# A change to a kernel

A Trainium2 kernel in raw Bass. Each change is traced through the code before it is run; then its result is given, and at the end why.

## The inputs

From the reference program:

~~~python
D_MODEL = 1024
BATCH = 1
SEQ = 256
DEPTH = 2
N_A_LAYERS = DEPTH // 2
N_B_LAYERS = DEPTH - N_A_LAYERS
N_SUBLAYERS = 3
GLA_HEADS = 4
GLA_DK = D_MODEL // 2 // GLA_HEADS
GLA_DV = D_MODEL // GLA_HEADS
GLA_GATE_RANK = 16
GLA_TAU = 16.0
GLA_CHUNK = 64
MLA_HEADS = 8
QK_NOPE = 128
QK_ROPE = 64
V_HEAD = 128
KV_LORA = 256
Q_LORA = 384
ROPE_THETA = 10000.0
Q_BLOCK = 128
D_FF = 2816
EPS = 1e-6
MAX_POS_OFFSET = 1024
N_MIXERS = 2
N_CONV_LAYERS = (DEPTH + N_MIXERS - 1) // N_MIXERS
N_ATTN_LAYERS = DEPTH // N_MIXERS
CONV_WIDTH = 3
ATT_HEADS = 8
ATT_HEAD_DIM = D_MODEL // (2 * ATT_HEADS)
PEER_HEADS = 8
PEER_KEYS = 128
PEER_N_EXPERTS = PEER_KEYS * PEER_KEYS
PEER_TOPK = 16
PEER_QK_DIM = 256
PEER_HALF = PEER_QK_DIM // 2
PEER_CHUNK = 128
DEEPNORM_ALPHA = (2.0 * DEPTH) ** 0.25
DEEPNORM_BETA = (8.0 * DEPTH) ** -0.25
LN_EPS = 1e-5
_drawn_inputs = setup_inputs
def setup_inputs(seed=0):
    out = dict(first_inputs(seed))
    for name, value in second_inputs(seed + 1).items():
        if name != "x":
            out[name + "_2"] = value
    return out
def setup_inputs(seed=0):
    import zlib
    import numpy as np
    out = dict(_drawn_inputs(seed))
    spreads = {}
    factors = {'kv_cond_b': 6.726, 'mla_g_q': 3.668, 'attn_subln_g_2': 22.784}
    for name, (base, spread) in spreads.items():
        noise = np.random.default_rng([zlib.crc32(name.encode()), seed]).standard_normal(out[name].shape)
        drawn = base * np.exp(spread * noise) if base else spread * noise
        out[name] = __import__('jax').numpy.asarray(drawn.astype(out[name].dtype))
    for name, factor in factors.items():
        out[name] = (out[name] * factor).astype(out[name].dtype)
    return out
~~~

## The kernel

This version passes the check below. Parts that the changes do not touch are left out, as marked.

~~~python
from contextlib import ExitStack
import numpy as np
import concourse.bass as bass
from concourse import mybir
F32 = mybir.dt.float32
I32 = mybir.dt.int32
U32 = mybir.dt.uint32
ALU = mybir.AluOpType
ACT = mybir.ActivationFunctionType
AX = mybir.AxisListType.X
P = 128
T = 256
TB = T // P
D = 1024
KD = D // P
HALF = 512
FF = 2816
FT = FF // P
# ... lines 19 to 22 left out
MH, NOPE, ROPE, VH, KVL, QL = 8, 128, 64, 128, 256, 384
THETA = 10000.0
AH, ADH = 8, 64
# ... lines 26 to 33 left out
MRING = 2
PAIRS = 8
# ... lines 36 to 42 stand in the diff
TURN_UNIT = (12, 15, 16, 17)
# ... lines 44 to 51 left out
class Turn:
    def __init__(self):
        self.n = 0
    def next(self, k=1):
        self.n += k
        return self.n
class Stage:
    def __init__(self, n, kind, which, unit, load, mod):
        self.n, self.kind, self.which = n, kind, which
        self.u, self.w, self.m = unit, load, mod
        self.mods = 2 * MOD_ROWS.get(kind, 3)
def plan(upto):
    stages, u, w, m = [], 0, 0, 0
    for n, (kind, which) in enumerate(STAGES[:upto]):
# ... lines 66 to 71 left out
    stages = plan(upto)
    with ExitStack() as ctx:
        _program(nc, ctx, a, out, stages)
def _program(nc, ctx, a, out, stages):
    def sb(name, shape, dt=F32):
        return ctx.enter_context(nc.sbuf_tensor(name, shape, dt))
    def sem(name):
        return ctx.enter_context(nc.semaphore(name))
    ring = sb("ring", [P, RING, 4096])
    mring = sb("mring", [P, MRING, 4, HALF])
    macc = sb("macc", [P, 2, HALF])
    brow = sb("brow", [P, 2, HALF])
    M = sb("M", [P, 2, 3, D])
    x = sb("x", [P, TB, D])
    h = sb("h", [P, TB, D])
    hT = sb("hT", [P, KD, T])
    arena = sb("arena", [P, ARENA])
    ident = sb("ident", [P, P])
    ones = sb("ones", [P, P])
    cvec = sb("cvec", [P, 2, KD])
    cact = sb("cact", [P, 2, KD])
# ... lines 93 to 114 left out
    actT = view(0, FT, T)
# ... lines 116 to 145 left out
    c_gb, c_gc, c_z = view(0, KD, T), view(2048, KD, T), view(4096, KD, T + 2)
    c_w = view(6288, 24)
    M_at = arena[:, 6400:9472].rearrange("p (v n) -> p v n", v=3)
    M_p1 = arena[:, 9472:12544].rearrange("p (v n) -> p v n", v=3)
# ... lines 150 to 161 left out
    p_diag = sb("p_diag", [P, PAIRS, P])
    gains = sb("gains", [P, KVL + QL + 2 * ADH])
# ... lines 164 to 170 left out
    s_e = gains[:, 320:384].rearrange("p (s n) -> p s n", s=2)
    s_sum = gains[:, 384:386]
# ... lines 173 to 180 stand in the diff
    psW = [ctx.enter_context(nc.psum_tensor(f"psW{i}", [P, HALF], F32)) for i in range(3)]
    psM = ctx.enter_context(nc.psum_tensor("psM", [P, HALF], F32))
# ... lines 183 to 185 left out
    m_loaded = [sem(f"m_loaded{i}") for i in range(MRING)]
    m_used = sem("m_used")
    b_loaded = [sem(f"b_loaded{i}") for i in range(2)]
    g_loaded = [sem(f"g_loaded{i}") for i in range(2)]
    ln_loaded = sem("ln_loaded")
    conv_ln_loaded = sem("conv_ln_loaded")
# ... lines 192 to 196 left out
    m_reduced = sem("m_reduced")
    m_stored = sem("m_stored")
    unit_full = sem("unit_full")
    unit_stored = sem("unit_stored")
    x_ready = sem("x_ready")
    h_ready = sem("h_ready")
# ... lines 203 to 205 left out
    cact_ready = sem("cact_ready")
# ... lines 207 to 213 left out
    pool_step = sem("pool_step")
# ... lines 215 to 225 stand in the diff
    d_stored = sem("d_stored")
# ... lines 227 to 238 left out
    diag_ready = sem("diag_ready")
# ... lines 240 to 245 stand in the diff
        return pair(s)[:, 0:D]
# ... lines 247 to 250 left out
    def slot(i, k, n):
        return ring[:, i % RING, 0:k * n].rearrange("p (k n) -> p k n", k=k)
# ... lines 253 to 302 left out
    landed, so_far = [], [0] * RING
# ... lines 304 to 307 left out
    def x_count(n):
        return TB * (1 + sum(s.kind != "kv" for s in stages[:n]))
    def h_count(n):
        return TB * sum(2 if s.kind == "gla" else 1 for s in stages[:n])
# ... lines 312 to 316 left out
    def output_done(eng, st, b):
        if b == 0:
            eng.wait_ge(first_ready, sum(s.kind != "kv" for s in stages[:st.n + 1]))
        else:
            eng.wait_ge(w_used, outputs[st.w + LOADS[st.kind] - 1])
    def mod_source(st):
# ... lines 323 to 325 left out
        if n < 7:
            layer, s = (0, n) if n < 3 else (1, n - 4)
            return (a["cond_w"][layer][:, 3 * D * s:3 * D * (s + 1)],
# ... lines 329 to 356 stand in the diff
    def first_row(n):
        return ring[:, n, 0:8 * HALF].rearrange("p (k n) -> p k n", k=8)
    def first_weights(eng, n):
        w = mod_source(stages[0])[0].rearrange("(p k) n -> p k n", p=P)
        eng.dma_start(first_row(n), w[:, :, HALF * n:HALF * (n + 1)]).then_inc(first_loaded[n], 16)
# ... lines 362 to 401 stand in the diff
        def fill(i):
            if i >= RING:
                slot_free(sp, i - RING)
            for d, s in loads[i][0]:
                sp.dma_start(d, s).then_inc(w_loaded[i % RING], 16)
        for i, name in enumerate(("c", "c_2")):
            sp.dma_start(cvec[:, i, :], a[name].rearrange("o (p k) -> p (o k)", p=P)).then_inc(c_loaded, 16)
        first_weights(sp, 1)
        first_weights(sp, 2)
        sp.dma_start(x[:], a["x"].rearrange("o (b p) n -> p (o b) n", p=P)).then_inc(x_loaded, 16)
# ... lines 412 to 425 left out
        sp.dma_start(cw24[:], a["conv_w_2"].rearrange("o w (k p) -> (o w k) p", p=P)).then_inc(misc_loaded, 16)
        def keys(which):
            sp.dma_start(t_sk, a["peer_sub_keys_2"][which].rearrange("s n d -> n s d")).then_inc(keys_loaded, 16)
        sp.wait_ge(first_used, 1)
        fill(1)
        for i in (2, 3):
            sp.wait_ge(first_summed, i - 1)
            fill(i)
        for st in stages:
            for j in range(RING if st.n == 0 else 0, LOADS[st.kind]):
                fill(st.w + j)
# ... lines 437 to 449 stand in the diff
                bb, cc = divmod(n - 2, CHUNKS)
                if CHUNK_UNIT[cc] is None:
                    sp.wait_ge(o_used, 4 * bb + cc - 11)
                else:
                    sp.wait_ge(a_full, FIRST_UNITS + BLOCK_UNITS * bb + CHUNK_UNIT[cc] + 1)
# ... lines 455 to 461 stand in the diff
                    sp.wait_ge(x_done, 2 * b + 1)
                    norm_rows(sp, 9, ln_loaded)
                if c == 18:
                    sp.wait_ge(x_done, 2 * b + 2)
                    norm_rows(sp, 8 if b == 0 else 10, ln_loaded)
                chunk(b, c)
                if b == 0 and c == 1:
                    sp.wait_ge(a_full, KEYS_UNIT + 1)
# ... lines 470 to 476 left out
        rows = a["peer_uv_2"].rearrange("l e n -> (l e) n")
# ... lines 478 to 490 left out
    def _(pool):
        chain = Turn()
        def link(ins):
            ins.then_inc(pool_step, 1)
# ... lines 495 to 501 stand in the diff
        pool.memset(ones[:], 1.0)
        pool.memset(eps6, EPS)
        pool.memset(eps5, LN_EPS)
        link(pool.affine_select(out=ident[:], in_=ident[:], compare_op=ALU.not_equal, fill=1.0, base=0,
                                pattern=[[-1, P]], channel_multiplier=1))
        link(pool.memset(tri[:], 1.0))
        link(pool.affine_select(out=tri[:], in_=tri[:], compare_op=ALU.is_ge, fill=0.0, base=0,
                                pattern=[[1, P]], channel_multiplier=-1))
# ... lines 510 to 512 left out
        link(pool.affine_select(out=dist[:], in_=dist[:], compare_op=ALU.is_ge, fill=-NEG, base=P,
# ... lines 514 to 555 stand in the diff
        t_h, t_att, t_turned = Turn(), Turn(), Turn()
# ... lines 557 to 561 left out
            pe.wait_ge(unit_stored, u + 1)
# ... lines 563 to 584 stand in the diff
                for i in range(MRING):
# ... lines 586 to 588 left out
                    ins.then_inc(m_used, 1)
# ... lines 590 to 594 left out
            else:
                pe.wait_ge(first_summed, n - 1)
                pe.matmul(psM[:], ones[:], macc[:, n % 2, :], start=True, stop=False)
# ... lines 598 to 606 stand in the diff
# ... lines 607 to 632 left out
        def by_weights(u, w, rhs, kd, tiles, c0=0):
            for t in range(0, tiles, 2):
                ps = open_unit(u)
                for j in range(2):
                    for k in range(kd):
                        ins = pe.matmul(ps[:, j * T:(j + 1) * T], w[:, k, c0 + (t + j) * P:c0 + (t + j + 1) * P],
                                        rhs[:, k, :], start=(k == 0), stop=(k == kd - 1))
                ins.then_inc(unit_full, 1)
                u += 1
            return u
        def by_tokens(u, w, lhs, kd, n):
# ... lines 644 to 650 stand in the diff
                for f in range(2):
# ... lines 652 to 659 stand in the diff
                for b in range(TB):
# ... lines 661 to 670 stand in the diff
                        arrived(i + k // 4)
                    ins = rows_of(k, b)
                    if b == 0 and k == kt - 1:
# ... lines 674 to 679 stand in the diff
            w = slot(st.w, KD, HALF)
            for b in range(TB):
# ... lines 682 to 688 stand in the diff
                w = slot(i, KD, HALF)
                for c in range(2):
                    ps = open_unit(u)
                    for part in range(2):
                        for k in range(KD):
                            ins = pe.matmul(ps[:, part * T:(part + 1) * T],
                                            w[:, k, part * 256 + c * P:part * 256 + (c + 1) * P], hT[:, k, :],
# ... lines 696 to 706 stand in the diff
# ... lines 707 to 718 left out
            for j in range(4):
# ... lines 720 to 724 left out
                if j == 0:
                    have(st.u + 5)
                    for b in range(TB):
                        ps = open_unit(u)
# ... lines 729 to 735 stand in the diff
# ... lines 736 to 742 left out
# ... lines 743 to 749 stand in the diff
# ... lines 750 to 773 left out
            for b in range(TB):
                for g in range(2):
# ... lines 776 to 788 left out
# ... lines 789 to 795 stand in the diff
            u = st.u
            arrived(i)
            for b in range(TB):
                u = turn_block(u, b)
# ... lines 800 to 806 stand in the diff
                    pe.transpose(ps[:, j * P:(j + 1) * P], kv_c[:, b, j * P:(j + 1) * P], ident[:])
# ... lines 808 to 819 stand in the diff
            arrived(i)
            for b in range(TB):
# ... lines 822 to 828 stand in the diff
# ... lines 829 to 832 left out
# ... lines 833 to 842 stand in the diff
# ... lines 843 to 877 left out
            for s, (b, g) in enumerate(steps):
# ... lines 879 to 881 left out
                turn(u, s, b)
# ... lines 883 to 889 stand in the diff
# ... lines 890 to 894 left out
            u = block_by_weights(u, slot(i, KD, HALF), 0)
# ... lines 896 to 908 stand in the diff
# ... lines 909 to 916 left out
        def turn_a(src, b):
            pe.wait_ge(h_ready, t_h.next())
# ... lines 919 to 1140 left out
        for st in stages[:-1]:
# ... lines 1142 to 1144 left out
    def _(act):
        t_step, t_in, t_var = Turn(), Turn(), Turn()
        def link(ins):
            ins.then_inc(act_step, 1)
            act.wait_ge(act_step, t_step.next())
# ... lines 1150 to 1209 left out
        def store_a(dst, src, scale=1.0):
# ... lines 1211 to 1388 left out
        def x_roots(st, b):
            if st.n < 7:
                act.wait_ge(x_ready, x_count(st.n) - TB + b + 1)
# ... lines 1392 to 1397 left out
        for st in stages[:-1]:
            table[st.kind](st)
# ... lines 1400 to 1407 stand in the diff
        tail()
    @block.vector
    def _(dve):
        t_step, t_act, t_root = Turn(), Turn(), Turn()
        def link(ins):
            ins.then_inc(dve_step, 1)
            dve.wait_ge(dve_step, t_step.next())
# ... lines 1415 to 1417 left out
        def store(u, dst, src):
            full(u)
            dve.tensor_copy(dst, src).then_inc(unit_stored, 1)
# ... lines 1421 to 1473 stand in the diff
                u = store(u, hT[:, 4 * g:4 * g + 4, b * P:(b + 1) * P], ps)
            return u
        def store_turned(u):
            for b in range(TB):
# ... lines 1478 to 1484 stand in the diff
                link(dve.reciprocal(roots[:, b:b + 1], roots[:, b:b + 1]))
                link(dve.scalar_tensor_tensor(h[:, b, :], x[:, b, :], roots[:, b:b + 1], M[:, par, 1, :],
                                              ALU.mult, ALU.mult))
            else:
                dve.wait_ge(x_ready, x_count(st.n) - TB + b + 1)
                link(dve.tensor_tensor(h[:, b, :], x[:, b, :], M[:, par, 1, :], ALU.mult))
# ... lines 1491 to 1497 stand in the diff
                link(dve.scalar_tensor_tensor(h[:, b, :], psF[:, b, :], roots[:, b:b + 1], M[:, par, 2, :],
                                              ALU.mult, ALU.mult))
                dve.tensor_tensor(x[:, b, :], x[:, b, :], h[:, b, :], ALU.add).then_inc(x_ready, 1)
# ... lines 1501 to 1503 left out
            normalise(b, 0).then_inc(x_ready, 1)
# ... lines 1505 to 1510 left out
        def normalise(b, loaded):
# ... lines 1512 to 1517 left out
            else:
                dve.wait_ge(conv_ln_loaded, 32)
            link(dve.tensor_tensor(x[:, b, :], x[:, b, :], ln[:, 0, :], ALU.mult))
            return dve.tensor_tensor(x[:, b, :], x[:, b, :], ln[:, 1, :], ALU.add)
        def ffn(st):
            u = st.u + 2
            sgb = sg.rearrange("p s (c t) -> p s c t", c=2)
            for b in range(TB):
                if b:
                    u = store_block(u, 1)
                ps = full(u)[:, T:2 * T].rearrange("p (c t) -> p c t", c=2)
# ... lines 1529 to 1553 stand in the diff
# ... lines 1554 to 1556 left out
            for j in range(4):
                dst = g_v if j < 2 else g_r
# ... lines 1559 to 1563 left out
                if j == 1:
                    for b in range(TB):
                        from_act()
                        link(dve.scalar_tensor_tensor(g_la[:, b, :], g_la[:, b, :], 0.0, g_tmp[:, b, :],
# ... lines 1568 to 1580 stand in the diff
# ... lines 1581 to 1609 left out
            for b in range(TB):
# ... lines 1611 to 1613 left out
                                                   ALU.mult, ALU.mult)
# ... lines 1615 to 1621 stand in the diff
            y1, y2 = dst[:, :, 0:ROPE // 2], dst[:, :, ROPE // 2:ROPE]
# ... lines 1623 to 1628 left out
        def kv(st):
# ... lines 1630 to 1636 left out
            for b in range(TB):
# ... lines 1638 to 1641 left out
# ... lines 1642 to 1662 stand in the diff
            for b in range(TB):
# ... lines 1664 to 1670 stand in the diff
                dve.scalar_tensor_tensor(m_c[:, b, :], m_c[:, b, :], stats[:, b:b + 1], g_ql,
                                         ALU.mult, ALU.mult).then_inc(yT_ready, 1)
            for b in range(TB):
# ... lines 1674 to 1680 stand in the diff
            for b in range(TB):
                raw = m_t[:, 2 * b:2 * b + 2, :].rearrange("p a (h c) -> p (a h) c", c=ROPE)
# ... lines 1683 to 1689 stand in the diff
                n = (s // 4 + 1) * P
# ... lines 1691 to 1693 left out
                dve.scalar_tensor_tensor(p, ps[:, :, 0:n], (NOPE + ROPE) ** -0.5,
                                         m_mask[:, 2 * P - n:].unsqueeze(1).to_broadcast([P, 2, n]),
                                         ALU.mult, ALU.add).then_inc(unit_stored, 1)
# ... lines 1697 to 1701 left out
            for s in range(8):
# ... lines 1703 to 1712 left out
                dst = m_pT[:, s % 2].rearrange("p (h k) t -> p h k t", h=2)[:, :, 0:b + 1, :]
# ... lines 1714 to 1720 stand in the diff
            u = store(u, c_w, psW[u % 3][:, 0:24])
            for b in range(TB):
# ... lines 1723 to 1729 stand in the diff
# ... lines 1730 to 1732 left out
                    else:
                        full(u)
# ... lines 1735 to 1741 stand in the diff
# ... lines 1742 to 1744 left out
                    else:
# ... lines 1746 to 1752 stand in the diff
# ... lines 1753 to 1896 left out
        def tail():
            beside = [first_choices(), attend(0), attend(1), finish_first()]
# ... lines 1899 to 1908 left out
        d_units = Turn()
# ... lines 1910 to 1916 stand in the diff
            dve.wait_ge(first_loaded[n], 16)
            w, acc = first_row(n), macc[:, n % 2, :]
            link(dve.tensor_scalar(acc, w[:, 0, :], cact[:, 0, 0:1], None, ALU.mult))
            for k in range(1, KD):
                ins = dve.scalar_tensor_tensor(acc, w[:, k, :], cact[:, 0, k:k + 1], acc, ALU.mult, ALU.add)
# ... lines 1922 to 1930 stand in the diff
        prepare(stages[0], 1)
# ... lines 1932 to 1958 left out
        for st in stages[:-1]:
# ... lines 1960 to 1994 left out
~~~

## The check

Each version is built for the chip and then run in the instruction-level simulator with its race detector on. The run must end, and the outputs must be finite and agree with the reference within bounds. A version can fail by a data race, a semaphore race, a deadlock, NaN or inf, wrong values, a read of memory that it has not written, or a refusal by the build. The simulator fills memory that was never written with NaN and refuses most reads of bytes that still belong to an earlier tile.

## Change 1, to the kernel above

~~~diff
--- before.py
+++ after.py
@@ -36,7 +36,7 @@
 GROUP = 2
 STEPS = NSLOT // GROUP
 CHUNKS = 24
-FAR = 12
+CONV_HALVES, CONV_ROWS = (2, 4, 4, 4, 0, 0), (0, 1, 2, 2, 2, 0)
 KEYS_UNIT, LAST_QUERY, SCORE_UNIT = 2, (7, 10, 14, 18), ((4, 11, 15, 19), (9, 13, 17, 20))
 FIRST_UNITS, BLOCK_UNITS = 21, 35
 CHUNK_UNIT = (2, 3, 4, 5, 6, 7, 8, 9, 10, 11, 13, 14, None, None, None, None, 23, 24, 25, 27, 28, 30, 31, 33)
@@ -173,8 +173,6 @@
     s_g = gout[:].rearrange("p (b n) -> p b n", b=TB)
     s_idx = lamt[:].bitcast(U32)
     s_oh = macc[:, 0, :].rearrange("p (n k) -> p n k", k=PK)
-    far_w = h[:].rearrange("p b (k n) -> p b k n", k=2)
-    far_acc = p_diag[:].rearrange("p s t -> p (s t)").rearrange("p (r n) -> p r n", r=2)
     invf = sb("invf", [P, ROPE // 2])
     cw24 = sb("cw24", [24, P])
     psF = ctx.enter_context(nc.psum_tensor("psF", [P, TB, D], F32))
@@ -215,11 +213,6 @@
     state_ready = sem("state_ready")
     idx_ready = sem("idx_ready")
     first_used = sem("first_used")
-    far_loaded = [sem(f"far_loaded{i}") for i in range(2)]
-    far_bias_loaded = sem("far_bias_loaded")
-    far_used = sem("far_used")
-    far_reduced = sem("far_reduced")
-    far_stored = sem("far_stored")
     a_full = sem("a_full")
     a_stored = sem("a_stored")
     d_full = sem("d_full")
@@ -240,6 +233,7 @@
     stored = sem("stored")
     last = stages[-1]
     ffn3, conv7, peer8 = stages[6:9]
+    attn9, peer10 = Stage(9, "attn", 0, 0, 0, 0), Stage(10, "peer", 1, 0, 0, 0)
     def pair(s):
         return ring[:, (s // 2 + peer8.w) % RING, (s % 2) * 2 * D:(s % 2 + 1) * 2 * D]
     def row_u(s):
@@ -329,28 +323,26 @@
                     a["cond_b"][layer][3 * D * s:3 * D * (s + 1)], 0)
         i, m = divmod(n - 7, 2)
         return a["ada_w_2"][i, m], a["ada_b_2"][i, m], 1
-    pieces = [(st, j) for st in stages for j in range(st.mods)]
-    def early(st):
-        return 4 if st.kind in ("ffn", "peer") else st.mods
-    def hooked(st, q, of):
-        turn = list(range(st.m + early(st), st.m + st.mods))
-        if st.n + 1 < len(stages):
-            nx = stages[st.n + 1]
-            if st is conv7:
-                turn = list(range(nx.m + 4, nx.m + 6))
-            else:
-                turn += range(nx.m, nx.m + early(nx))
-            if st is ffn3:
-                turn += range(peer8.m, peer8.m + 4)
-        return turn[len(turn) * max(q - 1, 0) // of:len(turn) * q // of]
-    def half(n):
-        return 2 * (n - 3)
+    def rows_of(n, lo, hi):
+        st = (stages + [attn9, peer10])[n]
+        return [(st, j) for j in range(lo, hi)]
+    beside = {0: rows_of(0, 4, 6) + rows_of(1, 0, 6) + rows_of(2, 0, 4),
+              2: rows_of(2, 4, 6) + rows_of(3, 0, 4) + rows_of(4, 0, 4),
+              4: rows_of(4, 4, 6) + rows_of(5, 0, 6) + rows_of(6, 0, 4),
+              6: rows_of(6, 4, 6) + rows_of(7, 0, 6) + rows_of(8, 0, 4) + rows_of(9, 0, 6),
+              7: rows_of(8, 4, 6) + rows_of(10, 0, 6)}
+    pieces = [row for n in (0, 2, 4, 6, 7) for row in beside[n]]
+    def first_piece(st):
+        return sum(len(rows) for n, rows in beside.items() if n < st.n)
+    def halves_done(st, unit):
+        rate = 3 if st is ffn3 else 2
+        return min(2 * len(beside[st.n]), max(unit - 1, 0) * rate // 2)
+    def row_at(st, unit):
+        return sum(2 * r + 2 <= halves_done(st, unit - 2) for r in range(len(beside[st.n])))
     def have_weights(eng, i):
         eng.wait_ge(m_loaded[i % MRING], 16 * (i // MRING + 1))
-    def have_bias(eng, n):
-        eng.wait_ge(b_loaded[n % 2], 16 * ((n - 4) // 2 + 1))
     def modulation_weights(eng, i):
-        st, j = pieces[i // 2 + 3 if i >= 2 else 0]
+        st, j = pieces[i // 2 - 1] if i >= 2 else (stages[0], 0)
         w = mod_source(st)[0].rearrange("(p k) n -> p k n", p=P)
         q = i % 2
         eng.dma_start(mring[:, i % MRING], w[:, 4 * q:4 * q + 4, HALF * j:HALF * (j + 1)]).then_inc(m_loaded[i % MRING], 16)
@@ -362,40 +354,30 @@
     def bias_row(eng, n):
         st, j = pieces[n]
         b = mod_source(st)[1].rearrange("(o n) -> o n", o=1)
+        if n >= 2:
+            eng.wait_ge(m_used, 2 * n)
         eng.dma_start(brow[0:1, n % 2, :], b[:, HALF * j:HALF * (j + 1)])\
             .then_inc(b_loaded[n % 2], 16)
-    def far_source(r):
-        m, j = divmod(r, 6)
-        return a["ada_w_2"][1, m].rearrange("(p k) n -> p k n", p=P)[:, :, HALF * j:HALF * (j + 1)]
-    def far_row(r):
-        m, j = divmod(r, 6)
-        return (M_p1 if m else M_at)[:, j // 2, (j % 2) * HALF:(j % 2 + 1) * HALF]
-    def far_quarters(eng, r):
-        for q in range(4):
-            n = 4 * r + q
-            if n >= 2:
-                eng.wait_ge(far_used, n - 1)
-            eng.dma_start(far_w[:, n % 2], far_source(r)[:, 2 * q:2 * q + 2, :]).then_inc(far_loaded[n % 2], 16)
+    def row_target(st, j):
+        m = (M_at, M_p1)[st.n - 9] if st.n >= 9 else M[:, st.n % 2]
+        return m[:, j // 2, (j % 2) * HALF:(j % 2 + 1) * HALF]
     def norm_rows(eng, n, landed):
         i, m = divmod(n - 7, 2)
         for j, name in enumerate(("ln_g_2", "ln_b_2")):
             eng.dma_start(ln[:, j, :], a[name][i, m:m + 1, :].to_broadcast([P, D])).then_inc(landed, 16)
-    def gains(eng, st):
+    def gain(eng, st, kind):
         par = st.n % 2
         if st.n >= 2:
-            eng.wait_ge(x_ready, x_count(st.n - 1))
-            if stages[st.n - 2].kind == "kv":
-                eng.wait_ge(h_ready, h_count(st.n - 1))
-        if st.n >= 7:
-            norm_rows(eng, st.n, conv_ln_loaded)
-        elif st.kind == "kv":
-            eng.dma_start(M[:, par, 1, :], a["kv_g_in"].rearrange("(o n) -> o n", o=1).to_broadcast([P, D]))\
-                .then_inc(g_loaded[par], 32)
+            if kind == 1:
+                eng.wait_ge(h_ready, h_count(st.n - 2) + TB)
+            else:
+                eng.wait_ge(x_ready, x_count(st.n - 1))
+        if st.kind == "kv":
+            g = a["kv_g_in"].rearrange("(o n) -> o n", o=1)
         else:
             layer, s = (0, st.n) if st.n < 3 else (1, st.n - 4)
-            for j in range(2):
-                eng.dma_start(M[:, par, 1 + j, :], a["norm_g"][layer, s, j:j + 1, :].to_broadcast([P, D]))\
-                    .then_inc(g_loaded[par], 16)
+            g = a["norm_g"][layer, s, kind - 1:kind, :]
+        eng.dma_start(M[:, par, kind, :], g.to_broadcast([P, D])).then_inc(g_loaded[par], 32 if st.kind == "kv" else 16)
     block = ctx.enter_context(nc.Block())
     @block.sync
     def _(sp):
@@ -437,13 +419,6 @@
                 if st is peer8 and j == 1:
                     sp.wait_ge(yT_ready, 7)
                     keys(0)
-                if st is ffn3 and j == 3:
-                    sp.wait_ge(x_ready, x_count(6))
-                    for m, dst in ((0, M_at), (1, M_p1)):
-                        b = a["ada_b_2"][1, m].rearrange("(o n) -> o n", o=1)
-                        sp.dma_start(dst.rearrange("p v n -> p (v n)"), b.to_broadcast([P, 3 * D])).then_inc(far_bias_loaded, 16)
-                if st is ffn3 and j >= 4 and j - 4 < FAR:
-                    far_quarters(sp, j - 4)
         def chunk(b, c):
             n = CHUNKS * b + c
             if n >= 2:
@@ -455,7 +430,7 @@
             sp.dma_start(mring[:, n % 2].rearrange("p k n -> p (k n)"), a["tail_w_2"][c]).then_inc(chunk_loaded[n % 2], 16)
         sp.wait_ge(x_ready, x_count(8))
         norm_rows(sp, 8, ln_loaded)
-        sp.wait_ge(m_used, half(len(pieces)))
+        sp.wait_ge(m_used, 2 * len(pieces) + 2)
         for b in range(TB):
             for c in range(CHUNKS):
                 if c == 6:
@@ -495,7 +470,8 @@
             pool.wait_ge(pool_step, chain.next())
         for i in range(MRING):
             modulation_weights(pool, i)
-        gains(pool, stages[0])
+        gain(pool, stages[0], 1)
+        gain(pool, stages[0], 2)
         pool.dma_start(arena[0:1, 12544:14592], mod_source(stages[0])[1].rearrange("(o n) -> o n", o=1)[:, 0:4 * HALF])\
             .then_inc(first_bias_loaded, 16)
         link(pool.memset(ident[:], 0.0))
@@ -514,42 +490,16 @@
                                 pattern=[[-1, 2 * P]], channel_multiplier=1))
         link(pool.iota(p_iota.bitcast(I32), [[1, PK]], base=0, channel_multiplier=0))
         pool.tensor_copy(p_iota, p_iota.bitcast(I32)).then_inc(const_ready, 1)
-        def load(i):
-            pool.wait_ge(m_used, i - MRING + 1)
-            modulation_weights(pool, i)
-        def modulation(st):
-            for j in range(0 if st.n else 4, st.mods):
-                n = st.m + j
-                if n >= 6:
-                    pool.wait_ge(m_reduced, n - 1)
-                bias_row(pool, n)
-                acc = macc[:, n % 2, :]
-                for q in range(2):
-                    i = half(n) + q
-                    have_weights(pool, i)
-                    w, c = mring[:, i % MRING], cact[:, int(st.n >= 7), 4 * q:4 * q + 4]
-                    link(pool.tensor_tensor(w, w, c.unsqueeze(2).to_broadcast([P, 4, HALF]), ALU.mult))
-                    link(pool.tensor_tensor(w[:, 0:2], w[:, 0:2], w[:, 2:4], ALU.add))
-                    if q:
-                        link(pool.tensor_tensor(acc, acc, w[:, 0, :], ALU.add))
-                        link(pool.tensor_tensor(acc, acc, w[:, 1, :], ALU.add))
-                        have_bias(pool, n)
-                        ins = pool.tensor_tensor(acc[0:1], acc[0:1], brow[0:1, n % 2, :], ALU.add)
-                    else:
-                        if n < 6:
-                            pool.wait_ge(m_reduced, n - 1)
-                        ins = pool.tensor_tensor(acc, w[:, 0, :], w[:, 1, :], ALU.add)
-                    ins.then_inc(m_used, 1)
-                    pool.wait_ge(m_used, i + 1)
-                    if i + MRING < half(len(pieces)):
-                        load(i + MRING)
-                if j == 1 and st.n and st is not peer8:
-                    gains(pool, st)
-        pool.wait_ge(cact_ready, 1)
-        for i in range(MRING, 2 * MRING):
-            load(i)
-        for st in stages:
-            modulation(st)
+        for n, (st, j) in enumerate(pieces):
+            if st.n < 7 and st.n and j in (2, 4):
+                gain(pool, st, j // 2)
+            if st is conv7 and j == 0:
+                pool.wait_ge(x_ready, x_count(6))
+                norm_rows(pool, 7, conv_ln_loaded)
+            bias_row(pool, n)
+            for i in (2 * n + 2, 2 * n + 3):
+                pool.wait_ge(m_used, i - MRING + 1)
+                modulation_weights(pool, i)
         pool_gathers(pool)
     @block.tensor
     def _(pe):
@@ -563,22 +513,18 @@
         def arrived(i):
             pe.wait_ge(w_loaded[i % RING], landed[i])
         rows_taken = Turn()
-        far_taken = Turn()
         def row_bank():
             if rows_taken.n:
                 pe.wait_ge(m_stored, rows_taken.n)
-            if far_taken.n:
-                pe.wait_ge(far_stored, far_taken.n)
-        def sum_row(n):
+        def sum_row():
+            n = rows_taken.n - 4
             row_bank()
-            pe.wait_ge(m_used, half(n) + 2)
+            pe.wait_ge(m_used, 2 * n + 4)
             pe.matmul(psM[:], ones[:], macc[:, n % 2, :], start=True, stop=True).then_inc(m_reduced, 1)
             rows_taken.next()
-        def far_sum(r):
-            row_bank()
-            pe.wait_ge(far_used, 4 * r + 4)
-            pe.matmul(psM[:], ones[:], far_acc[:, r % 2, :], start=True, stop=True).then_inc(far_reduced, 1)
-            far_taken.next()
+        def sums_at(st, unit):
+            for _ in range(row_at(st, unit) - row_at(st, unit - 1)):
+                sum_row()
         def first_modulation(n):
             row_bank()
             if n == 0:
@@ -598,9 +544,6 @@
             pe.wait_ge(first_bias_loaded, 16)
             pe.matmul(psM[:], ones[0:1, :], first_bias[:, n, :], start=False, stop=True).then_inc(m_reduced, 1)
             rows_taken.next()
-        def hook(st, q, of):
-            for n in hooked(st, q, of):
-                sum_row(n)
         def turn_block(u, b):
             pe.wait_ge(h_ready, t_h.next())
             for g in range(2):
@@ -644,7 +587,7 @@
             for b in range(TB):
                 u = block_by_tokens(u, w, lhs, kd, n, b)
             return u
-        def project(st, i, lhs, kt, of):
+        def project(st, i, lhs, kt):
             tail = 4 * ((kt - 1) // 4 - 1)
             def rows_of(k, b):
                 w = slot(i + k // 4, 4, D)
@@ -652,8 +595,6 @@
                     ins = pe.matmul(psF[:, b, f * HALF:(f + 1) * HALF], lhs[:, k, b * P:(b + 1) * P],
                                     w[:, k % 4, f * HALF:(f + 1) * HALF], start=(k == 0), stop=(k == kt - 1))
                 return ins
-            if tail == 0:
-                hook(st, of, of)
             for k in range(tail):
                 if k % 4 == 0:
                     arrived(i + k // 4)
@@ -661,10 +602,14 @@
                     ins = rows_of(k, b)
                 if k % 4 == 3:
                     ins.then_inc(w_used, 1)
-                if k == 3:
-                    hook(st, of, of)
-                if st is ffn3 and k in (3, 7, 11):
-                    far_sum(9 + k // 4)
+                if k % 4 == 3:
+                    late = rows_taken.n - 4 - first_piece(st)
+                    if k == 3:
+                        late = row_at(st, FT + 1) - late
+                    else:
+                        late = min(1, len(beside[st.n]) - late)
+                    for _ in range(late):
+                        sum_row()
             for b in range(TB):
                 for k in range(tail, kt):
                     if b == 0 and k % 4 == 0:
@@ -674,6 +619,9 @@
                         ins.then_inc(first_ready, 1)
                     if b == 1 and (k % 4 == 3 or k == kt - 1):
                         ins.then_inc(w_used, 1)
+                if b == 0 and st is conv7:
+                    while rows_taken.n - 4 < len(pieces):
+                        sum_row()
         def ffn(st):
             u = st.u
             arrived(st.w)
@@ -682,7 +630,6 @@
                 u = turn_block(u, b)
                 have(u - 1)
                 u = block_by_weights(u, w, b)
-            hook(st, 0, 11)
             for s in range(1, 11):
                 i = st.w + s
                 arrived(i)
@@ -696,11 +643,9 @@
                                             start=(k == 0), stop=(k == KD - 1))
                     ins.then_inc(unit_full, 1)
                     u += 1
-                hook(st, s, 11)
-                if st is ffn3 and s >= 2:
-                    far_sum(s - 2)
+                    sums_at(st, 2 * s + c)
             have(u - 1)
-            project(st, st.w + 11, actT, FT, 11)
+            project(st, st.w + 11, actT, FT)
         def gla(st):
             i = st.w
             u = turn_block(st.u, 0)
@@ -729,7 +674,6 @@
                         pe.matmul(ps[:], g_low[0:GRANK, b * P:(b + 1) * P], g_wup[0:GRANK, :], start=True, stop=False)
                         pe.matmul(ps[:], ones[0:1, :], brs, start=False, stop=True).then_inc(unit_full, 1)
                         u += 1
-                hook(st, j, 6)
             pe.wait_ge(state_ready, 1)
             for g in range(2):
                 ps = open_unit(u)
@@ -743,7 +687,6 @@
             for j in range(2):
                 arrived(i + 5 + j)
                 u = by_weights(u, slot(i + 5 + j, KD, HALF), hT, KD, 4)
-                hook(st, 4 + j, 6)
             pe.wait_ge(state_ready, 2)
             for b in range(TB):
                 ps = open_unit(u)
@@ -789,7 +732,7 @@
                     u += 1
             u = transposes(u)
             have(u - 1)
-            project(st, i + 7, hT, KD, 6)
+            project(st, i + 7, hT, KD)
             assert u == st.u + UNITS["gla"]
         def kv(st):
             i = st.w
@@ -800,7 +743,6 @@
                 have(u - 1)
                 u = block_by_tokens(u, slot(i, KD, KVL + ROPE), hT, KD, KVL + ROPE, b)
             for b in range(TB):
-                hook(st, b, TB + 1)
                 pe.wait_ge(yT_ready, t_turned.next())
                 ps = open_unit(u)
                 for j in range(2):
@@ -808,12 +750,10 @@
                 pe.transpose(ps[:, 2 * P:3 * P], kv_r[:, b, :], ident[:]).then_inc(unit_full, 1)
                 u += 1
             have(u - 1)
-            hook(st, TB, TB + 1)
             for j in range(2):
                 arrived(i + 1 + j)
                 u = by_weights(u, slot_kv(i + 1 + j, 0), kv_cT, 2, 4)
                 u = by_tokens(u, slot_kv(i + 1 + j, 1), kv_cT, 2, HALF)
-            hook(st, TB + 1, TB + 1)
         def mla(st):
             i = st.w
             u = st.u
@@ -822,7 +762,6 @@
                 u = turn_block(u, b)
                 have(u - 1)
                 u = block_by_tokens(u, slot(i, KD, QL), hT, KD, QL, b)
-            hook(st, 0, 3)
             for b in range(TB):
                 pe.wait_ge(yT_ready, t_turned.next())
                 ps = open_unit(u)
@@ -833,10 +772,8 @@
             have(u - 1)
             arrived(i + 1)
             u = by_weights(u, slot(i + 1, 3, D), m_cT, 3, 8)
-            hook(st, 1, 3)
             arrived(i + 2)
             u = by_tokens(u, slot(i + 2, 3, 512), m_cT, 3, 512)
-            hook(st, 2, 3)
             for b in range(TB):
                 pe.wait_ge(yT_ready, t_turned.next())
                 ps = open_unit(u)
@@ -883,7 +820,7 @@
                 value(u + 1, s, b, g)
                 u += 2
             have(u - 1)
-            project(st, i + 3, hT, KD, 3)
+            project(st, i + 3, hT, KD)
         def conv(st):
             i = st.w
             u = turn_block(st.u, 0)
@@ -896,13 +833,14 @@
             u = turn_block(u, 1)
             have(u - 1)
             u = block_by_weights(u, slot(i, KD, HALF), 1)
-            hook(st, 0, 6)
             for j in range(1, 6):
                 arrived(i + j)
-                u = by_weights(u, slot(i + j, KD, HALF), hT, KD, 4)
-                hook(st, j, 6)
+                for c in range(2):
+                    u = by_weights(u, slot(i + j, KD, HALF), hT, KD, 2, 2 * c * P)
+                    if CONV_ROWS[j] > c:
+                        sum_row()
             pe.wait_ge(yT_ready, t_turned.next())
-            project(st, i + 6, c_gc, KD, 6)
+            project(st, i + 6, c_gc, KD)
         a_units, d_units = Turn(), Turn()
         def open_a():
             if a_units.n >= 2:
@@ -1400,8 +1338,6 @@
             for b in range(TB):
                 if st.kind not in ("kv", "conv"):
                     output_done(act, st, b)
-                    if st is ffn3:
-                        act.wait_ge(far_used, 4 * FAR)
                     root_mean_square(st, psF[:, b, :], b)
                 if st.n < 6:
                     x_roots(stages[st.n + 1], b)
@@ -1421,53 +1357,49 @@
             return u + 1
         def from_act(k=1):
             dve.wait_ge(act_result_ready, t_act.next(k))
-        def store_row(st, j):
-            dve.wait_ge(m_reduced, st.m + j + 1)
-            kind, half = divmod(j, 2)
-            dst = M[:, st.n % 2, kind, half * HALF:(half + 1) * HALF]
+        rows_taken, halves_taken = Turn(), Turn()
+        def half_step():
+            i = halves_taken.n + 2
+            n, q = divmod(halves_taken.n, 2)
+            st = pieces[n][0]
+            if q == 0:
+                dve.wait_ge(m_reduced, n + 3)
+            have_weights(dve, i)
+            acc = macc[:, n % 2, :]
+            for k in range(4):
+                w, c = mring[:, i % MRING, k, :], cact[:, int(st.n >= 7), 4 * q + k:4 * q + k + 1]
+                if q == k == 0:
+                    ins = dve.tensor_scalar(acc, w, c, None, ALU.mult)
+                else:
+                    ins = dve.scalar_tensor_tensor(acc, w, c, acc, ALU.mult, ALU.add)
+                if k < 3 or q:
+                    link(ins)
+            if q:
+                dve.wait_ge(b_loaded[n % 2], 16 * (n // 2 + 1))
+                ins = dve.tensor_tensor(acc[0:1], acc[0:1], brow[0:1, n % 2, :], ALU.add)
+            ins.then_inc(m_used, 1)
+            dve.wait_ge(m_used, i + 1)
+            halves_taken.next()
+        def store_row():
+            n = rows_taken.n
+            st, j = pieces[n - 4] if n >= 4 else (stages[0], n)
+            dve.wait_ge(m_reduced, n + 1)
+            kind, dst = j // 2, row_target(st, j)
             if kind == 0:
                 ins = dve.tensor_copy(dst, psM[:])
             elif st.n >= 7:
                 ins = dve.tensor_scalar(dst, psM[:], 1.0, None, ALU.add)
             else:
-                dve.wait_ge(g_loaded[st.n % 2], 32 * (st.n // 2 + 1))
+                dve.wait_ge(g_loaded[st.n % 2], 32 * (st.n // 2) + 16 * kind)
+                if st.kind == "kv":
+                    dve.wait_ge(g_loaded[st.n % 2], 32 * (st.n // 2) + 32)
                 if kind == 1:
                     ins = dve.scalar_tensor_tensor(dst, psM[:], 1.0, dst, ALU.add, ALU.mult)
                 else:
                     ins = dve.scalar_tensor_tensor(dst, psM[:], 0.5 if st.kind == "ffn" else 1.0, dst,
                                                    ALU.mult, ALU.mult)
             ins.then_inc(m_stored, 1)
-        def hook(st, q, of):
-            for n in hooked(st, q, of):
-                store_row(*pieces[n])
-        def far_half(n):
-            r = n // 2
-            if n % 2 == 0 and r >= 2:
-                dve.wait_ge(far_reduced, r - 1)
-            for q in (2 * (n % 2), 2 * (n % 2) + 1):
-                k = 4 * r + q
-                dve.wait_ge(far_loaded[k % 2], 16 * (k // 2 + 1))
-                for j in range(2):
-                    w, acc = far_w[:, k % 2, j, :], far_acc[:, r % 2, :]
-                    c = cact[:, 1, 2 * q + j:2 * q + j + 1]
-                    if q == j == 0:
-                        link(dve.tensor_scalar(acc, w, c, None, ALU.mult))
-                    else:
-                        ins = dve.scalar_tensor_tensor(acc, w, c, acc, ALU.mult, ALU.add)
-                        if j == 0:
-                            link(ins)
-                ins.then_inc(far_used, 1)
-                dve.wait_ge(far_used, k + 1)
-        def far_store(r):
-            dve.wait_ge(far_reduced, r + 1)
-            if r == 0:
-                dve.wait_ge(far_bias_loaded, 32)
-            dst = far_row(r)
-            if r % 6 < 2:
-                ins = dve.tensor_tensor(dst, dst, psM[:], ALU.add)
-            else:
-                ins = dve.scalar_tensor_tensor(dst, psM[:], 1.0, dst, ALU.add, ALU.add)
-            ins.then_inc(far_stored, 1)
+            rows_taken.next()
         def store_block(u, b):
             for g in range(2):
                 ps = psW[u % 3][:].rearrange("p (j t) -> p j t", j=4)
@@ -1478,7 +1410,7 @@
                 u = store_block(u, b)
             return u
         def prepare(st, b):
-            dve.wait_ge(m_stored, st.m + early(st))
+            dve.wait_ge(m_stored, 4 if st.n == 0 else 5 + pieces.index((st, 3)))
             par = st.n % 2
             if st.n < 7:
                 dve.wait_ge(root_ready, t_root.next())
@@ -1491,7 +1423,7 @@
             dve.tensor_tensor(h[:, b, :], h[:, b, :], M[:, par, 0, :], ALU.add).then_inc(h_ready, 1)
         def finish(st, b):
             par = st.n % 2
-            dve.wait_ge(m_stored, st.m + st.mods)
+            dve.wait_ge(m_stored, 5 + pieces.index((st, 5)))
             if st.n < 7:
                 dve.wait_ge(root_ready, t_root.next())
                 link(dve.reciprocal(roots[:, b:b + 1], roots[:, b:b + 1]))
@@ -1529,25 +1461,21 @@
                 dve.wait_ge(gate_ready, t_gate.next())
                 dve.tensor_tensor(actT[:, 0:2, b * P:(b + 1) * P], sgb[:, b], ps, ALU.mult).then_inc(unit_stored, 1)
                 u += 1
-            hook(st, 0, 11)
             for j in range(2, FT):
                 ps = full(u)
                 dve.wait_ge(gate_ready, t_gate.next())
                 dve.tensor_tensor(actT[:, j, :], sg[:, j % 2, :], ps[:, T:2 * T], ALU.mult).then_inc(unit_stored, 1)
                 u += 1
-                if st is ffn3:
-                    far_half(j - 2)
-                if j % 2:
-                    hook(st, j // 2, 11)
-                    if st is ffn3 and j >= 5:
-                        far_store((j - 5) // 2)
-            hook(st, 11, 11)
-            if st is ffn3:
-                far_store(9)
-                for r in (10, 11):
-                    far_half(2 * r)
-                    far_half(2 * r + 1)
-                    far_store(r)
+                for _ in range(halves_done(st, j) - halves_done(st, j - 1)):
+                    half_step()
+                for _ in range(row_at(st, j) - row_at(st, j - 1)):
+                    store_row()
+            while rows_taken.n - 4 - first_piece(st) < row_at(st, FT + 1):
+                store_row()
+            while rows_taken.n - 4 - first_piece(st) < len(beside[st.n]):
+                half_step()
+                half_step()
+                store_row()
         def gla(st):
             dve.memset(g_att, 0.0)
             u = st.u + 2
@@ -1568,13 +1496,11 @@
                                                       ALU.min, ALU.subtract))
                         ins = dve.tensor_scalar(g_la[:, b, :], g_la[:, b, :], 1.0 / GTAU, None, ALU.mult)
                     ins.then_inc(state_ready, 1)
-                hook(st, j, 6)
             for g in range(2):
                 u = store(u, g_b[:, 2 * g:2 * g + 2, :], psW[u % 3][:].rearrange("p (a b) -> p a b", a=2))
             for j, dst in enumerate((g_q, g_k)):
                 for g in range(2):
                     u = store(u, dst[:, 2 * g:2 * g + 2, :], psW[u % 3][:].rearrange("p (a b) -> p a b", a=2))
-                hook(st, 4 + j, 6)
             from_act(4)
             dve.wait_ge(unit_stored, u)
             dec = stats[:, 16:32].rearrange("p (a b) -> p a b", a=GH)
@@ -1615,7 +1541,6 @@
                 link(ins)
                 dve.tensor_tensor(h[:, b, :], h[:, b, :], g_r[:, b, :], ALU.mult).then_inc(h_ready, 1)
             u = store_turned(u)
-            hook(st, 6, 6)
         def rotate(dst, src, b, heads, tmp):
             cs = [rope[:, i, b, :].unsqueeze(1).to_broadcast([P, heads, ROPE // 2]) for i in range(2)]
             x1, x2 = src[:, :, 0:ROPE // 2], src[:, :, ROPE // 2:ROPE]
@@ -1642,21 +1567,18 @@
                 tmp = view(2048, 2, 1, ROPE // 2)
                 link(rotate(kv_r[:, b:b + 1, 0:ROPE], kv_raw[:, b:b + 1, KVL:], b, 1, tmp))
                 dve.tensor_copy(kv_r[:, b, ROPE:], kv_r[:, b, 0:ROPE]).then_inc(yT_ready, 1)
-                hook(st, b, TB + 1)
             for b in range(TB):
                 ps = full(u)
                 dve.tensor_copy(kv_cT[:, :, b * P:(b + 1) * P], ps[:, 0:2 * P].rearrange("p (a b) -> p a b", a=2))
                 dve.tensor_copy(krT[0:ROPE, 0, b * P:(b + 1) * P], ps[0:ROPE, 2 * P:3 * P])
                 dve.tensor_copy(krT[ROPE:, 1, b * P:(b + 1) * P], ps[ROPE:, 2 * P:3 * P]).then_inc(unit_stored, 1)
                 u += 1
-            hook(st, TB, TB + 1)
             for j in range(2):
                 for g in range(2):
                     u = store(u, knT[:, 4 * j + 2 * g:4 * j + 2 * g + 2, :],
                               psW[u % 3][:].rearrange("p (a b) -> p a b", a=2))
                 for b in range(TB):
                     u = store(u, vmla[:, b, j * HALF:(j + 1) * HALF], psW[u % 3][:])
-            hook(st, TB + 1, TB + 1)
         def mla(st):
             dve.tensor_scalar(m_mask, dist[:], 1e30, NEG, ALU.is_ge, ALU.mult)
             u = st.u + 2
@@ -1664,7 +1586,6 @@
                 if b:
                     u = store_block(u, 1)
                 u = store(u, m_c[:, b, :], psW[u % 3][:, 0:QL])
-            hook(st, 0, 3)
             for b in range(TB):
                 from_act()
                 link(dve.reciprocal(stats[:, b:b + 1], stats[:, b:b + 1]))
@@ -1674,7 +1595,6 @@
                 u = store(u, m_cT[:, :, b * P:(b + 1) * P], psW[u % 3][:, 0:QL].rearrange("p (a b) -> p a b", a=3))
             for g in range(4):
                 u = store(u, m_qnT[:, 2 * g:2 * g + 2, :], psW[u % 3][:].rearrange("p (a b) -> p a b", a=2))
-            hook(st, 1, 3)
             for b in range(TB):
                 u = store(u, m_t[:, 2 * b:2 * b + 2, :], psW[u % 3][:].rearrange("p (a b) -> p a b", a=2))
             dve.wait_ge(unit_stored, u)
@@ -1683,7 +1603,6 @@
                 dst = m_qr[:, b, :].rearrange("p (h c) -> p h c", c=ROPE)
                 tmp = h[:, b, 0:512].rearrange("p (a h c) -> p a h c", a=2, h=MH)
                 rotate(dst, raw, b, MH, tmp).then_inc(yT_ready, 1)
-            hook(st, 2, 3)
             for b in range(TB):
                 u = store(u, m_qrT[:, :, b * P:(b + 1) * P], psW[u % 3][:].rearrange("p (a b) -> p a b", a=4))
             def masked(u, s):
@@ -1714,7 +1633,6 @@
                 u = store(u, dst, src)
                 u = store(u, hT[:, 2 * g:2 * g + 2, b * P:(b + 1) * P],
                           psW[u % 3][:, 0:2 * P].rearrange("p (a b) -> p a b", a=2))
-            hook(st, 3, 3)
         def conv(st):
             dve.memset(c_z[:, :, 0:2], 0.0)
             u = st.u + 2
@@ -1723,7 +1641,8 @@
                 if b:
                     u = store_block(u, 1)
                 u = store(u, c_gb[:, 0:4, b * P:(b + 1) * P], psW[u % 3][:].rearrange("p (a b) -> p a b", a=4))
-            hook(st, 0, 6)
+            for _ in range(CONV_HALVES[0]):
+                half_step()
             for j in range(1, 6):
                 for g in range(2):
                     ps = psW[u % 3][:].rearrange("p (a b) -> p a b", a=2)
@@ -1735,7 +1654,10 @@
                         dve.tensor_tensor(c_z[:, k:k + 2, 2:], c_gc[:, k:k + 2, :], ps, ALU.mult)\
                             .then_inc(unit_stored, 1)
                         u += 1
-                hook(st, j, 6)
+                    for _ in range(CONV_HALVES[j] // 2):
+                        half_step()
+                    if CONV_ROWS[j] > g:
+                        store_row()
             dve.wait_ge(unit_stored, u)
             for w in range(3):
                 for k in range(KD):
@@ -1746,7 +1668,10 @@
                         ins = dve.scalar_tensor_tensor(c_gc[:, k, :], z, c, c_gc[:, k, :], ALU.mult, ALU.add)
                 link(ins)
             dve.tensor_tensor(c_gc, c_gc, c_gb, ALU.mult).then_inc(yT_ready, 1)
-            hook(st, 6, 6)
+            while rows_taken.n - 4 < len(pieces):
+                half_step()
+                half_step()
+                store_row()
         def pause(clock, step):
             while clock.n < step:
                 clock.next()
@@ -1910,7 +1835,7 @@
         t_gate = Turn()
         dve.wait_ge(cact_ready, 1)
         dve.tensor_copy(cb, cact[:, 0, :].unsqueeze(2).to_broadcast([P, KD, P])).then_inc(cb_ready, 1)
-        store_row(stages[0], 0)
+        store_row()
         dve.wait_ge(x_loaded, 16)
         dve.sem_inc(x_ready, TB)
         for n in (2, 3):
@@ -1922,9 +1847,9 @@
                 if k < KD - 1:
                     link(ins)
             ins.then_inc(first_summed, 1)
-            store_row(stages[0], n - 1)
+            store_row()
         dve.wait_ge(const_ready, 1)
-        store_row(stages[0], 3)
+        store_row()
         table = {"ffn": ffn, "gla": gla, "kv": kv, "mla": mla, "conv": conv}
         prepare(stages[0], 0)
         store_block(stages[0].u, 0)
~~~

### Trace

1. Hunks in order.
 - FAR becomes CONV_HALVES/CONV_ROWS.
 - far_w, far_acc and the far semaphores go.
 - attn9/peer10 are added. `beside`, `pieces`, `halves_done` and `row_at` replace `hooked`.
 - brow gains an m_used wait. `row_target` sends rows to M, M_at or M_p1.
 - `gains` (two loads) becomes `gain` (one load per kind on g_loaded).
 - SP loses the far loads; its mring wait becomes `2 * len(pieces) + 2`.
 - Pool no longer computes macc; it only loads.
 - PE sums rows by schedule. DVE gets `half_step` and the counting `store_row`.
 - ffn, conv and project take new placements; gla, kv and mla lose their hooks.

2. Piece counts. beside[0] = 2+6+4 = 12, [2] = 10, [4] = 12, [6] = 2+6+4+6 = 18, [7] = 8, total 60. Two halves each give 120, plus PE's two for row 0, so m_used ends at 122 = `2 * len(pieces) + 2`. SP's reuse of mring for chunks therefore follows the last half.

3. Do PE and DVE agree per ffn? At rate 2, DVE at j=2 runs one half; by j=21 it has run 20. row_at(21) uses halves_done(19)=18, so 9 rows; row_at(23) gives 10. In project, tail = 4*(5-1) = 16: k=3 sums one row, k=7 and k=11 one each, k=15 none. That makes 12 in stage 0, and DVE's two while loops also reach 12. For ffn3, rate 3 gives 30 halves and row_at(21)=13, row_at(23)=15. k=3 sums two and k=7, 11, 15 one each, making 18. The counts agree.

4. Can ffn3 lock up? DVE's half for piece p waits for `m_reduced` p+3, which is the sum of piece p-2. At rate 3 that sum is placed on PE no later than after unit j, when DVE is at unit j. PE's sum needs halves from DVE unit j-2 and a row stored at an earlier unit. PE's two sums at k=3 need row 13 stored between them, which DVE's first while loop does without new halves. No cycle.

5. Conv. DVE runs half pairs r0 at j=0; r1, r2 at j=1; r3, r4 at j=2; r5, r6 at j=3. At j=2, g=0, r3 needs the sum of r1, which PE issues after its first unit of j=2. Rows stored are 1+2+2+2 = 7, and the eighth falls in the final while on DVE and after block 0 of project on PE. `by_weights(..., 2, 2 * c * P)` yields one unit covering columns 2c and 2c+1, so the units equal the former call of 4 tiles. This agrees too.

6. macc and m_used. Row 2 uses macc[0] and row 3 macc[1]; piece 0 waits for m_reduced 3, piece 1 for 4. PE increments m_used to 2 before DVE's first increment, because m_reduced 3 follows row 0. Each half has one m_used increment: for q=0, k=3 is unlinked and takes it; for q=1 the bias add takes it, with k=3 linked. Pool's load i waits for m_used i-1, so half i-2 is finished. brow for piece n waits for 2n, the second half of piece n-2. One load is in flight per m_loaded and per b_loaded semaphore.

7. M reuse. Stage 2 rows j 0..3 go to M[:,0,0:2] during stage 0, after both prepares; DVE has waited on PE units that depend on h_ready. gain(2,1) waits for h_ready TB; gain(2,2) waits for x_ready x_count(1), past finish of stage 0. gain(5,2) waits x_count(4), which covers stage 1, the last user of M[:,1,2], as kv has four rows. M_at (6400..9472) and M_p1 (up to 12544) lie past c_w at 6312 and actT at 5632. Values match the former bias + psM + 1.0, because the bias is now inside the sum.

8. prepare waits 5+index of (st,3), finish 5+index of (st,5): four first rows plus position plus one. Correct, with kv having (st,3).

9. g_loaded. The removed `store_row` waited `32 * (st.n // 2 + 1)`, the total of both loads. The new one waits `32 * (st.n // 2) + 16 * kind`. Question: can another load supply the 16 for kind 1? Pool starts with
 `gain(pool, stages[0], 1)`
 `gain(pool, stages[0], 2)`
 and both do `.then_inc(g_loaded[par], 16)` on g_loaded[0], with no wait between them. For stage 0 neither enters the `st.n >= 2` branch. DVE's store of row 2 has kind 1 and waits g_loaded[0] >= 16. The final count is 32, so any 16 of the 32 engine increments satisfy it.

10. Does queue order close that? The Trainium skill's page on DMA says that two DMAs in flight sharing one semaphore let a wait pass early, since engines of the later one can fill the count, and that the same queue does not order completions. The first load writes M[:,0,1,:], which the passing store reads and overwrites in place (`scalar_tensor_tensor(dst, psM[:], 1.0, dst, ...)`). DVE's other waits before it, on m_reduced, x_loaded and first_loaded, do not observe that load. Nothing printed closes it.

11. The same pattern recurs in stage 1: gain(1,1) is issued before piece 4, gain(1,2) before piece 6. The latter needs only m_used 12 for piece 5's second load, not the first load's arrival. DVE stores piece 4 after m_used 12, so both loads may be in flight at the 16 wait. For later stages gain(st,2) waits on x_ready, a finish after DVE consumed kind 1, so those separate. The kv load increments 32 alone and its second wait covers it.

12. Ranking. The counts, slots and schedules of the new row pipeline close, and no value or space fault appears. The g_loaded[0] wait for 16 is present on every schedule and comes very early, at row 2 of the first stage. A wait that either of two unordered loads can meet is a semaphore race, and the stale read behind it is its consequence. The forecast is a semaphore race; the remaining doubt is whether the check treats two loads of one queue as ordered.

Verdict before the run: it fails with a semaphore race (chance of passing: 27 in 100).

### Result

The version failed with a semaphore race.

~~~text
SemaphoreRace: DVE (I-12713) waits for semaphore $112 g_loaded1 >= 48, which can be met part-way through Pool (I-568) (incremented it to 64): on hardware the wait may pass before all of it has landed.
~~~

## Trying a fix

The message concerns stage 3, "kv". Stage 1 brings g_loaded[1] to 32; the "kv" load adds 32, reaching 64. For its kind 1 row, `store_row` waits `32 * (st.n // 2) + 16 * kind` = 48, then 64. Only half of that load can satisfy 48. The second wait protects the data, yet the first still stops inside an increment, so step 11's dismissal fails. The change's new wait line set it off. Steps 9 to 11 describe a related slip: stages 0 and 1 wait for 16 while two loads may share the semaphore. Here every `g_loaded` wait is to end on a load's full count. Dropping 48 alone leaves those 16s; waiting for 32 everywhere would deadlock stage 2, whose second gain follows stage 0's finish. One semaphore per parity and kind mends both.

~~~diff
--- before.py
+++ after.py
@@ -185,5 +185,5 @@
     m_used = sem("m_used")
     b_loaded = [sem(f"b_loaded{i}") for i in range(2)]
-    g_loaded = [sem(f"g_loaded{i}") for i in range(2)]
+    g_loaded = [sem(f"g_loaded{i}") for i in range(4)]
     ln_loaded = sem("ln_loaded")
     conv_ln_loaded = sem("conv_ln_loaded")
@@ -378,5 +378,5 @@
             layer, s = (0, st.n) if st.n < 3 else (1, st.n - 4)
             g = a["norm_g"][layer, s, kind - 1:kind, :]
-        eng.dma_start(M[:, par, kind, :], g.to_broadcast([P, D])).then_inc(g_loaded[par], 32 if st.kind == "kv" else 16)
+        eng.dma_start(M[:, par, kind, :], g.to_broadcast([P, D])).then_inc(g_loaded[2 * (kind - 1) + par], 16)
     block = ctx.enter_context(nc.Block())
     @block.sync
@@ -1391,7 +1391,6 @@
                 ins = dve.tensor_scalar(dst, psM[:], 1.0, None, ALU.add)
             else:
-                dve.wait_ge(g_loaded[st.n % 2], 32 * (st.n // 2) + 16 * kind)
-                if st.kind == "kv":
-                    dve.wait_ge(g_loaded[st.n % 2], 32 * (st.n // 2) + 32)
+                loads = sum(s.n % 2 == st.n % 2 and (kind == 1 or s.kind != "kv") for s in stages[:st.n + 1])
+                dve.wait_ge(g_loaded[2 * (kind - 1) + st.n % 2], 16 * loads)
                 if kind == 1:
                     ins = dve.scalar_tensor_tensor(dst, psM[:], 1.0, dst, ALU.add, ALU.mult)
~~~

Each semaphore now carries one kind of one parity, and its next load waits for an h_ready or x_ready that follows the DVE's earlier wait. Odd kind 1 counts 16, 32, 48; odd kind 2 counts 16, 32, as "kv" loads none. Two semaphores are added where the change removed six. No wait demands a later load, so no deadlock is added. The remaining risk is a second fault in the later stages, which the stopped run may have hidden. Chance of passing: 80 in 100.

The patched version passed the check.

The pass confirms that the halfway wait was the reported fault; it was not run on a chip, and the split was not tested apart from the dropped 48. For kv the program does as before, since the 64 wait already stood there. "a related slip" is not shown: full waits on later Pool loads already cover the 16s. Stage 5, whose two loads also share one semaphore, is omitted from the cause but covered by the split. No overlap is given up.

## Why change 1 failed

The rule comes from the message, and the Trainium skill's DMA page agrees: an intermediate value does not tell which bytes have landed. Before the change, one wait for `32 * (st.n // 2 + 1)` covered the whole load. In the failing version the full wait still stood before the read of `dst`, so for kv only the checker objects: the repair removes a useless wait rather than a stale read.

The trace in hindsight. The right outcome was forecast by a wrong cause. Steps 9 and 10 blamed stage 0's wait for 16; the reported wait is kv's. Step 11 cleared that one because "its second wait covers it", which is true of the data but not of the first wait. Step 11 also says of later stages "so those separate". For stage 5 the reason given is false: `gain` kind 2 waits for `x_count(4)`, met at stage 2's finish, before `beside[4]` consumes kind 1.

The failing run reported no fault at the 16 waits. The Trainium skill's DMA page warns of two loads in flight on one semaphore. It also says that an engine's semaphore increment lands only after every earlier write from that engine, and that all 16 engines increment for a load issued from Pool; each of these stores follows a full wait on a later Pool load (`first_bias_loaded` on PE for stage 0, `m_loaded` on DVE for stage 1). By that, step 10's "Nothing printed closes it" does not hold. Nor does step 11's "both loads may be in flight": `m_used` 12 follows the DVE's full wait on the second half of piece 4, which Pool loads after `gain(1,1)`, so the first load has landed before `gain(1,2)` is issued. A stale read there is not shown. The patched version gives each kind its own semaphore, so those waits no longer rest on that argument; no chip was run.

To carry over. When a wait on a DMA semaphore is split into steps, check each threshold against the increment of every load that feeds it: one load adding 32 that no earlier wait covers makes the halfway value a race even where a full wait follows.
